# A change to a kernel

A Trainium2 kernel in raw Bass. Each change is traced through the code before it is run; then its result is given, and at the end why.

## The inputs

From the reference program:

~~~python
D_MODEL = 1024
BATCH = 1
SEQ = 1024
DEPTH = 1
HEAD_DIM = 64
Q_BLOCK = 128
EPS = 1e-6
A_HEADS = 8
A_W = A_HEADS * HEAD_DIM
B_HEADS = 8
B_W = B_HEADS * HEAD_DIM
B_Q_RANK = 256
B_KV_RANK = 128
IDX_HEADS = 8
IDX_DIM = 32
IDX_TOPK_MAX = 256
C_GROUPS = ((128, 1), (512, 4), (2048, 16))
C_HEADS_PER_GROUP = 4
C_HEADS = C_HEADS_PER_GROUP * len(C_GROUPS)
C_W = C_HEADS * HEAD_DIM
IN_WIDTHS = (A_W, A_W, A_W, A_HEADS, A_W,
             B_Q_RANK, B_KV_RANK, IDX_DIM, IDX_HEADS, B_W,
             C_W, C_W, C_W, C_W,
             D_MODEL, D_MODEL, D_MODEL)
D_IN = sum(IN_WIDTHS)
kernel_name = "hybrid_fox_dsa_dilated_gated"
F32 = jnp.float32
_drawn_inputs = setup_inputs
def setup_inputs(seed: int = 0) -> dict:
    key = jax.random.key(seed)
    ks = jax.random.split(key, 16)
    nrm = lambda k, shape, fan_in: jax.random.normal(k, shape, F32) * (fan_in ** -0.5)
    return {
        "x": jax.random.normal(ks[0], (BATCH, SEQ, D_MODEL), F32),
        "norm_g": 1.0 + 0.05 * jax.random.normal(ks[1], (DEPTH, D_MODEL), F32),
        "w_in": nrm(ks[2], (DEPTH, D_MODEL, D_IN), D_MODEL),
        "b_forget": 1.0 + 0.5 * jax.random.normal(ks[3], (DEPTH, A_HEADS), F32),
        "g_cq": 1.0 + 0.05 * jax.random.normal(ks[4], (DEPTH, B_Q_RANK), F32),
        "w_uq": nrm(ks[5], (DEPTH, B_Q_RANK, B_W), B_Q_RANK),
        "w_uq_idx": nrm(ks[6], (DEPTH, B_Q_RANK, IDX_HEADS * IDX_DIM), B_Q_RANK),
        "g_ckv": 1.0 + 0.05 * jax.random.normal(ks[7], (DEPTH, B_KV_RANK), F32),
        "w_ukv": nrm(ks[8], (DEPTH, B_KV_RANK, 2 * HEAD_DIM), B_KV_RANK),
        "w_a": nrm(ks[9], (DEPTH, A_W, D_MODEL), A_W),
        "w_b": nrm(ks[10], (DEPTH, B_W, D_MODEL), B_W),
        "w_c": nrm(ks[11], (DEPTH, C_W, D_MODEL), C_W),
        "w_o": nrm(ks[12], (DEPTH, D_MODEL, D_MODEL), D_MODEL),
        "final_g": 1.0 + 0.05 * jax.random.normal(ks[13], (D_MODEL,), F32),
    }
def setup_inputs(seed=0):
    import zlib
    import numpy as np
    out = dict(_drawn_inputs(seed))
    spreads = {}
    factors = {'g_ckv': 6.884}
    for name, (base, spread) in spreads.items():
        noise = np.random.default_rng([zlib.crc32(name.encode()), seed]).standard_normal(out[name].shape)
        drawn = base * np.exp(spread * noise) if base else spread * noise
        out[name] = __import__('jax').numpy.asarray(drawn.astype(out[name].dtype))
    for name, factor in factors.items():
        out[name] = (out[name] * factor).astype(out[name].dtype)
    return out
~~~

## The kernel

This version passes the check below. Parts that the changes do not touch are left out, as marked.

~~~python
from contextlib import ExitStack
import numpy as np
import concourse.bass as bass
from concourse import mybir
P = 128
D = 1024
T = 1024
KC = D // P
TB = T // P
HALF = 512
HD = 64
A_HEADS, B_HEADS, C_HEADS, IDX_HEADS = 8, 8, 12, 8
# ... lines 13 to 23 left out
COL, at = {}, 0
# ... lines 25 to 30 left out
ACTF = mybir.ActivationFunctionType
# ... lines 32 to 34 left out
RATE_B = 0.84
# ... lines 36 to 38 left out
SHARES = 3
PW = 432
NCH = {"a": 4, "b": 4, "c": 6}
def c_slope(h):
    return float(np.float32(2.0 ** (-8.0 * (h + 1) / C_HEADS)))
def build_plan():
    plan, uses, blocks = [], [0] * 4, []
    count = {"ring": 0, "tp": 0, "hs": 0, "S": 0, "L": 0, "unit": 0, "z": 0, "zt": 0, "qk": 0}
    tiles, unit_of_tp, units_seen, last_split = {}, [], [], {}
# ... lines 48 to 50 left out
    def ring():
        count["ring"] += 1
        return use(2 + count["ring"] % 2)
    def nxt(name, n=1):
        count[name] += n
        return count[name] - n
    def step(kind, **kw):
        plan.append((kind, kw))
        return kw
# ... lines 60 to 77 left out
    def tile_pieces(kind, c, src, chunks=KC, parts=1, **kw):
        u = [use(0), use(1)]
        tiles[kind, c] = u
# ... lines 81 to 95 left out
        for base in range(0, chunks, 4):
            nk = min(4, chunks - base)
            last = base + nk == chunks
# ... lines 99 to 116 left out
    def pump(pieces):
        waiting = len(soon)
        owed[0] += pieces
        while owed[0] >= 1 and fill:
            owed[0] -= 1
            flush_later()
            try:
                next(fill[0])
            except StopIteration:
                fill.pop(0)
                owed[0] += 1
                continue
            while waiting and soon:
                waiting -= 1
                soon.pop(0)()
        while waiting and soon:
            waiting -= 1
            soon.pop(0)()
        if not fill:
            owed[0] = 0.0
    def flush():
        while fill:
            pump(1)
        flush_later()
        flush_soon()
    picking = [("bit", n) for n in range(32)] + [("bound", 0), ("above", 0), ("above", 1), ("count", 0), ("equal", 0), ("equal", 1)]
    picking += [(kind, i) for i in range(2, TB) for kind in ("ties", "mask")]
    def pick():
# ... lines 145 to 191 stand in the diff
            if x["br"] == "b" and s == 0:
                next(fill[0])
                owed[0] = 0.5
# ... lines 195 to 209 stand in the diff
                    flush()
                    fill.extend(qkv(br, ch + 1) if ch + 1 < NCH[br] else after())
            def v_turns(ch=ch):
# ... lines 213 to 228 stand in the diff
        for half in range(2):
            step("share_turn", br=br, half=half, use=ring())
    def merge(br):
        n = NCH[br]
        early = EARLY if br == "a" else 0
        for c in range(early, n):
            for piece, _ in enumerate(tile_pieces("z" + br, c, "h", br=br)):
# ... lines 236 to 255 left out
    def turn_back(half, parts, free=None):
# ... lines 257 to 294 left out
    for parts in ((0, 1), (2, 3)):
# ... lines 296 to 357 left out
    assert not picking
    step("phase", name="a")
    attend("a", lambda: [tile_pieces("ea", c, "h") for c in range(EARLY)] + [merge("a")])
    step("phase", name="b")
# ... lines 362 to 368 stand in the diff
    fill.append(merge("b"))
    flush()
    step("phase", name="o")
    first_wo = len(blocks)
    for half in range(2):
        for cc in range(KC):
            blocks.append(dict(kind="wo", nk=4, c=cc, half=half))
# ... lines 376 to 387 left out
    plan = ordered
    return plan, blocks, dict(unit_of_tp=unit_of_tp, units=units_seen, tiles=tiles, first_wo=first_wo)
def hybrid_layer_kernel(nc, x, norm_g, w_in, b_forget, g_cq, w_uq, w_uq_idx, g_ckv, w_ukv, w_a, w_b, w_c, w_o, final_g,
                        out):
    plan, blocks, info = build_plan()
    tiles, units = info["tiles"], info["units"]
    with ExitStack() as ctx:
        def sb(name, shape, dt=F32, es=ctx):
# ... lines 396 to 401 left out
        def at(kib, name, shape, dt=F32):
            with ExitStack() as es:
                if kib:
                    sb(name + "_below", [P, int(kib * 256)], F32, es)
                return sb(name, shape, dt, es)
# ... lines 407 to 422 left out
        Y = {"c": at(0, "yc", [P, 6, T]), "a": at(0, "ya", [P, 4, T]), "b": at(64, "yb", [P, 4, T])}
# ... lines 424 to 426 left out
        def by_turns(tiles, channels):
            return [tiles[ch % len(tiles)] for ch in range(channels)]
        k_c = [hi_lo(k, f"kc{k}") for k in (16, 88, 80)]
        Q = {"c": by_turns([hi_lo(k, f"qc{k}") for k in (24, 36)], NCH["c"]),
             "a": by_turns([hi_lo(k, f"qa{k}") for k in (80, 16)], NCH["a"])}
        K = {"c": [k_c[0], k_c[1], k_c[0], k_c[1], k_c[2],
                   (at(64, "kc_high", [P, T], F32R)[:], at(72, "kc_low", [P, T], F32R)[:])],
             "a": by_turns([hi_lo(k, f"ka{k}") for k in (88, 56)], NCH["a"])}
# ... lines 435 to 441 stand in the diff
        bits, cand, keep, pos, val, thr, over, above, carry, need = (state[:, i, :] for i in range(10))
        pos, val, thr, over, need = (t.bitcast(F32) for t in (pos, val, thr, over, need))
        bmc = at(62, "bmc", [P, 2, 2 * P])
        negc = [at(k, f"negc{k}", [P, T]) for k in (64, 48, 52)]
        khb, qb, srow = at(80, "khb", [P, 2, T], F32R), at(88, "qb", [P, 2, 2, HALF], F32R), at(76, "srow", [P, T])
        statT, natS = at(24, "statT", [8, 3, T]), at(36, "natS", [P, TB, 3, 2, 4])
# ... lines 448 to 464 left out
        share_b = sb("share_b", [P, SHARES, HALF])
        ident = sb("ident", [P, P])
        tri_b = sb("tri_b", [P, P], BF16)
# ... lines 468 to 474 left out
        den = wnat
        top8 = sb("top8", [P, 8])
        nmax = sb("nmax", [P, 8])
        ssq = sb("ssq", [P, TB])
# ... lines 479 to 484 stand in the diff
        banks8 = [slot[0][:, 0:HALF], slot[0][:, HALF:T], slot[1][:, 0:HALF], slot[1][:, HALF:T],
                  bank[2][:], bank[3][:], bank[0][:], bank[1][:]]
        qb_dram = nc.dram_tensor("qb_scratch", [B_HEADS // 2, P, T], F32, kind="Internal").ap()
        kb_dram = nc.dram_tensor("kb_scratch", [P, 2, T], F32R, kind="Internal").ap()
        vb_dram = nc.dram_tensor("vb_scratch", [P, TB, HD], F32, kind="Internal").ap()
        share_dram = {br: nc.dram_tensor(f"share_scratch_{br}", [C_HEADS, T], F32, kind="Internal").ap() for br in "cab"}
        cum_dram = nc.dram_tensor("cum_scratch", [A_HEADS, T], F32, kind="Internal").ap()
# ... lines 492 to 498 left out
        bank_full = [sem(f"bank_full{i}") for i in range(4)]
        bank_free = [sem(f"bank_free{i}") for i in range(4)]
        slot_full, slot_free, logit_ready = sem("slot_full"), sem("slot_free"), sem("logit_ready")
# ... lines 502 to 511 left out
        cum_stored, negc_in = sem("cum_stored"), [sem(f"negc_in{i}") for i in range(4)]
# ... lines 513 to 518 left out
        bias_ready = sem("bias_ready")
# ... lines 520 to 529 left out
        def full(eng, u):
            eng.wait_ge(bank_full[u[0]], u[1] + 1)
        def freed(eng, u):
            eng.wait_ge(bank_free[u[0]], u[1] + 1)
        def claim(pe, u):
            if u[1]:
                pe.wait_ge(bank_free[u[0]], u[1])
# ... lines 537 to 545 left out
        def block_done(eng, n):
            if blocks[n]["last"]:
                full(eng, blocks[n]["done"])
            else:
                eng.wait_ge(w_used, sum(not b["last"] for b in blocks[:n + 1]))
        loads, arrived = [], [0] * RAW
        for n, b in enumerate(blocks):
            rows = slice(b.get("base", 0) * P, (b.get("base", 0) + b["nk"]) * P)
            kind, c = b["kind"], b["c"]
            def cols(w, col, width=P):
# ... lines 556 to 584 left out
        def logit_bias(u, hh):
            if u["br"] == "a":
                return negc[(2 * u["ch"] + hh) % 4][:, 0:u["W"]]
            if u["br"] == "b":
                return score_of(u["b"])
            return bmc[:, hh, 0:P] if u["ch"] // 2 == 2 else bmc[:, hh, 2 * P - u["W"]:2 * P]
        def stats_of(u, hh):
            if u["br"] == "c":
                h4 = 2 * (u["ch"] % 2) + hh
                return stat[:, u["ch"] // 2, u["b"], 0, h4:h4 + 1], stat[:, u["ch"] // 2, u["b"], 1, h4:h4 + 1]
            k, h = (u["L"] + hh) % 8, 2 * u["ch"] + hh
# ... lines 596 to 603 stand in the diff
        for kind, a in plan:
            steps.setdefault(kind, []).append(a)
        last_low = {"w" + br: max(z["hs"] for z in steps["z_split"] if z["br"] == br) + 1 for br in "cab"}
        mix_base = {"a": 0, "b": 2 * KC}
        b_low = max(r["hs"] for r in steps["back"] if r["part"] < 3) + 1
        last_S, last_pv, last_logit = {}, {}, {}
        for u in units:
            last_S[u["br"], u["ch"]] = last_slot(u)
            last_pv[u["br"], u["ch"]] = u["pv"]
            last_logit[u["br"], u["ch"]] = u["L"] + 1
        last_share_c = [a["zn"] for a in steps["z_product"] if a["br"] == "c"][-1]
        first_share_a = next(a["k"] for a in steps["share"] if a["br"] == "a")
        units_c = [u for u in units if u["br"] == "c"]
        stat_uses = [a["use"] for a in steps["stat_turn"]]
        def turned_room(eng, grp):
            if grp["tp"] >= PTS:
                full(eng, info["unit_of_tp"][grp["tp"] - PTS]["pv"])
# ... lines 621 to 634 left out
        def _(sp):
# ... lines 636 to 641 left out
            for j in range(4):
                for at_col, name, width in ((0, "cq", 384), (384, "kidx", 40), (424, "fa", 8)):
                    w = w_in[0, 2 * j * P:(2 * j + 2) * P, COL[name]:COL[name] + width].rearrange("(k p) c -> p k c", p=P)
                    sp.dma_start(pw_raw[:, 2 * j:2 * j + 2, at_col:at_col + width], w).then_inc(nat_in[j], 16)
# ... lines 646 to 666 left out
        def _(pool):
            g = nc.gpsimd
            chain = [0]
            def then(ins):
                chain[0] += 1
                ins.then_inc(pool_consts, 1)
                pool.wait_ge(pool_consts, chain[0])
# ... lines 674 to 701 left out
            for kind, a in plan:
                if kind == "phase":
# ... lines 704 to 714 left out
                    if a["name"] == "c":
                        bias = b_forget[0].rearrange("(o h) -> o h", o=1).to_broadcast([P, A_HEADS])
# ... lines 717 to 813 left out
        def _(pe):
# ... lines 815 to 819 left out
            for kind, a in plan:
# ... lines 821 to 878 left out
                elif kind == "gate_sums":
                    pe.wait_ge(gates_ready, 1)
                    for half, u in enumerate(a["u"]):
# ... lines 882 to 884 left out
                        ins.then_inc(bank_full[u[0]], 1)
                elif kind == "b_k":
                    pe.wait_ge(pw_low, 3)
                    for th, u in enumerate(a["u"]):
                        claim(pe, u)
                        ts = slice(th * HALF, (th + 1) * HALF)
                        split_product(bank[u[0]][:], ukv_hl[:, 0, 0:2, :], ukv_hl[:, 1, 0:2, :], ckv_hl[:, 0, ts],
                                      ckv_hl[:, 1, ts], True, True).then_inc(bank_full[u[0]], 1)
                elif kind == "b_v":
# ... lines 894 to 899 left out
                    ins.then_inc(bank_full[u[0]], 1)
                elif kind in ("b_q", "i_q"):
# ... lines 902 to 906 left out
                    ts, cols = slice(th * HALF, (th + 1) * HALF), slice(a["c"] * P, (a["c"] + 1) * P)
# ... lines 908 to 910 left out
                    ins.then_inc(bank_full[u[0]], 1)
                elif kind == "i_dots":
# ... lines 913 to 915 left out
                    if a["S"] >= 2:
                        pe.wait_ge(slot_free, a["S"] - 1)
# ... lines 918 to 920 left out
                    for i in a["rows"]:
                        W = (i + 1) * P
                        for c0 in range(0, W, HALF):
                            c1 = min(W, c0 + HALF)
# ... lines 925 to 927 left out
                    ins.then_inc(slot_full, 1)
                elif kind == "v_turn":
# ... lines 930 to 936 left out
                    ins.then_inc(bank_full[a["use"][0]], 1)
                elif kind == "logits":
                    br, W = a["br"], a["W"]
                    if br != "b" and a["b"] == 0:
                        for w in "qk":
                            for u in tiles[w + br, a["ch"]]:
# ... lines 943 to 947 left out
                        pe.wait_ge(slot_free, last_slot(a) - 1)
                    if br == "b":
                        tq = slice(a["b"] % 4 * P, (a["b"] % 4 + 1) * P)
                        qt, kt, first = (qb[:, a["b"] // 4, 0, :], qb[:, a["b"] // 4, 1, :]), (khb[:, 0, :], khb[:, 1, :]), 0
# ... lines 952 to 981 stand in the diff
                        first = a["b"] // 2 * 2
# ... lines 983 to 994 stand in the diff
                        pe.wait_ge(slot_free, units_c[-1]["S"] + 1)
                    for j in range(4):
                        b = 4 * a["half"] + j
                        ins = pe.transpose(bank[a["use"][0]][0:8, j * P:(j + 1) * P],
                                           stat[:, a["g"], b].rearrange("p a h -> p (a h)"), ident[:])
                    ins.then_inc(bank_full[a["use"][0]], 1)
                elif kind == "stat_back":
# ... lines 1002 to 1008 left out
                    ins.then_inc(bank_full[a["use"][0]], 1)
                elif kind == "share_turn":
# ... lines 1011 to 1018 left out
                    ins.then_inc(bank_full[a["use"][0]], 1)
                elif kind == "final":
                    pe.wait_ge(slot_free, a["S"])
                    for half in range(2):
# ... lines 1023 to 1026 left out
                        for cc, tb in order:
# ... lines 1028 to 1030 left out
                            if half == 0 and cc == 0 and tb >= 4:
                                b = (2, 3, 0, 1)[tb - 4]
                                pe.wait_ge(bank_free[b], a["uses"][b])
# ... lines 1034 to 1044 left out
        def _(act):
# ... lines 1046 to 1048 left out
            def then(ins):
                chain[0] += 1
                ins.then_inc(act_chain, 1)
                act.wait_ge(act_chain, chain[0])
# ... lines 1053 to 1071 left out
            for kind, a in plan:
# ... lines 1073 to 1079 left out
                elif kind == "x_norm":
# ... lines 1081 to 1083 left out
                    first, last = a["blocks"]
# ... lines 1085 to 1137 left out
                elif kind == "gate_sums":
                    for half, u in enumerate(a["u"]):
                        full(act, u)
                        A(f_cum[:, half * HALF:(half + 1) * HALF], bank[u[0]][0:A_HEADS, :], ACTF.Copy,
                          scale=-1.0).then_inc(bank_free[u[0]], 1)
# ... lines 1143 to 1146 left out
                elif kind == "b_v":
                    u = a["u"][0]
                    full(act, u)
                    A(v_st[:].rearrange("p b d -> p (b d)"), bank[u[0]][:], ACTF.Copy).then_inc(bank_free[u[0]], 1)
                elif kind == "q_split":
                    ch, half = a["ch"], a["half"]
                    act.wait_ge(qb_in[half], 16 * (ch + 1))
                    A(qb[:, half, 0, :], qb[:, half, 1, :].bitcast(F32), ACTF.Copy).then_inc(q_high, 1)
                elif kind in ("b_q", "i_q"):
                    c, th, u = a["c"], a["th"], a["u"]
                    if kind == "b_q":
# ... lines 1158 to 1161 left out
                        dst, scale, done_sem = bq_raw[:], qs[:, c:c + 1], bank_free[u[0]]
                    else:
                        if c:
                            act.wait_ge(kv_spilled, 32)
                        dst, scale, done_sem = iq_hl[c][:, 0, :], 1.0, high_ready
                    full(act, u)
                    A(dst[:, th * HALF:(th + 1) * HALF], bank[u[0]][:], ACTF.Copy, scale=scale).then_inc(done_sem, 1)
                elif kind == "i_dots":
                    act.wait_ge(slot_full, a["S"] + 1)
                    if a["n"] >= RELUS:
                        act.wait_ge(relu_used, a["n"] - RELUS + 1)
                    W = sum((i + 1) * P for i in a["rows"])
                    A(relu_t[:, a["n"] % RELUS, 0:W], slot[a["S"] % 2][:, 0:W], ACTF.Relu).then_inc(slot_free, 1)
                elif kind in ("qc", "qa", "kc", "ka", "vc", "va"):
                    br, what, th = kind[1], kind[0], a["th"]
                    if what == "v" and a["c"] and th == 0:
                        full(act, tiles["V" + br, a["c"] - 1, 1])
                    elif kind == "vc" and th == 0:
                        act.wait_ge(kv_spilled, 32)
                    elif what != "v" and a["c"] >= 2 and th == 0:
                        act.wait_ge(slot_full, last_S[br, a["c"] - 2] + 1)
                    elif br == "a" and a["c"] == 0 and th == 0:
                        act.wait_ge(slot_full, last_S["c", NCH["c"] - (1 if what == "v" else 2)] + 1)
# ... lines 1185 to 1193 left out
                    if what == "v":
                        ins.then_inc(bank_free[th], 1)
                    else:
                        ins.then_inc(qk_high, 1)
                elif kind == "v_turn":
# ... lines 1199 to 1202 left out
                    A(V[br][a["ch"] % 2][:, 4 * a["half"]:4 * a["half"] + 4, :].rearrange("p b c -> p (b c)"), bank[a["use"][0]][:],
                      ACTF.Copy).then_inc(bank_free[a["use"][0]], 1)
                elif kind == "logits":
                    if a["br"] == "c" and a["b"] == 0:
                        g = a["ch"] // 2
                        if a["ch"]:
                            act.wait_ge(logit_ready, last_logit["c", a["ch"] - 1] + 1)
                        else:
                            act.wait_ge(pool_consts, 12)
                        m = band if g < 2 else pairs
                        for hh in range(2):
                            A(bmc[:, hh, 0:m.shape[1]], m, ACTF.Copy,
# ... lines 1215 to 1227 stand in the diff
                    for grp in u["groups"][a["groups"]]:
                        b = grp["use"][0]
                        n = len(grp["parts"])
                        full(act, grp["use"])
                        turned_room(act, grp)
                        A(PT[u["br"]][:, grp["tp"] % PTS, 0:n, :].rearrange("p c q -> p (c q)"), bank[b][:, 0:n * P],
                          ACTF.Copy).then_inc(bank_free[b], 1)
# ... lines 1235 to 1241 stand in the diff
                    elif br == "c" and ch // 2 == 1:
# ... lines 1243 to 1249 stand in the diff
                        W = P * (j + 3)
                        A(idle_out[:, 0:W], score_of(j + 2), ACTF.Sign, bias=cand[:, j:j + 1].bitcast(F32), scale=-1.0,
                          accum_out=val[:, j:j + 1]).then_inc(act_counted, 1)
                        counted += 1
                        act.wait_ge(act_counted, counted)
                elif kind == "stat_turn":
                    if a["half"] == 0:
                        full(act, a["use"])
                        y, src = stat_rows(a)
                        A(y, src, ACTF.Copy).then_inc(bank_free[a["use"][0]], 1)
                elif kind == "stat_back":
                    full(act, a["use"])
                    A(natS[:].rearrange("p i g a h -> p (i g a h)"), bank[a["use"][0]][:, 0:TB * 24],
                      ACTF.Copy).then_inc(bank_free[a["use"][0]], 1)
                    act.wait_ge(share_diff, 1)
                    A(eS[:], eS[:], ACTF.Exp).then_inc(share_exp, 1)
                elif kind == "share_turn":
                    full(act, a["use"])
                    n = C_HEADS if a["br"] == "c" else A_HEADS
                    A(share_rows[a["br"]][0:n, a["half"] * HALF:(a["half"] + 1) * HALF], bank[a["use"][0]][0:n, :],
                      ACTF.Copy).then_inc(share_rows_full, 1)
                    act.wait_ge(share_rows_full, 2 * "cab".index(a["br"]) + a["half"] + 1)
                    act.sem_inc(bank_free[a["use"][0]], 1)
                elif kind == "z":
                    br, c, th = a["br"], a["c"], a["th"]
                    full(act, a["u"][th])
                    if a["held"] is not None:
                        act.wait_ge(low_ready, a["held"] + 1)
                    A(tm[:, 2 * th, :], bank[th][:], ACTF.Tanh, scale=0.5).then_inc(z_tanh, 1)
                elif kind == "z_early":
# ... lines 1280 to 1284 left out
                    A(tm_early[:, th, :], bank[th][:], ACTF.Tanh, scale=0.5).then_inc(z_tanh, 1)
                elif kind == "z_split":
                    th = a["th"]
                    act.wait_ge(z_mul, a["zn"] + 1)
                    A(YH[a["br"]][:, a["c"], th * HALF:(th + 1) * HALF], tm[:, 2 * th + 1, :], ACTF.Copy).then_inc(high_ready, 1)
                elif kind == "g":
# ... lines 1291 to 1298 left out
                    A(gate_of(br, c, th), bank[th][:], ACTF.Tanh, scale=0.5).then_inc(bank_free[th], 1)
                elif kind == "m_split":
# ... lines 1301 to 1304 left out
                    A(hs[:, 0, cc, :], mT[:, cc, :], ACTF.Copy, scale=0.25).then_inc(m_high, 1)
                elif kind == "final":
                    for cc in range(KC):
                        if cc >= KC - 2:
                            A(hs[:, 0, cc, :], mT[:, cc, :], ACTF.Copy, scale=0.25).then_inc(m_high, 1)
# ... lines 1310 to 1312 left out
                    for b in range(TB):
                        act.wait_ge(o_free, b + 1)
                        A(junk_o[:, 0:HALF], xo[b][:, 0:HALF], ACTF.Square, accum_out=top8[:, b:b + 1]).then_inc(o_ssq_first, 1)
                        act.wait_ge(res_ready, b + 1)
                        A(junk_o[:, HALF:D], xo[b][:, HALF:D], ACTF.Square, accum_out=ssq[:, b:b + 1]).then_inc(o_ssq, 1)
# ... lines 1318 to 1322 left out
        def _(dve):
# ... lines 1324 to 1326 left out
            def then(ins):
                chain[0] += 1
                ins.then_inc(dve_chain, 1)
                dve.wait_ge(dve_chain, chain[0])
# ... lines 1331 to 1343 left out
            def next_bit(n):
                if n == 0:
                    dve.wait_ge(pool_causal, PICKS)
                    for j in range(PICKS):
                        W = P * (j + 3)
# ... lines 1349 to 1362 left out
            def count(j, op):
                W = P * (j + 3)
# ... lines 1365 to 1373 left out
            for kind, a in plan:
# ... lines 1375 to 1382 left out
                elif kind == "x_norm":
# ... lines 1384 to 1387 left out
                    first, last = a["blocks"]
# ... lines 1389 to 1439 left out
                elif kind == "x_turn":
# ... lines 1441 to 1447 left out
                    ins.then_inc(bank_free[b], 1)
# ... lines 1449 to 1455 left out
                elif kind == "gates":
                    dve.wait_ge(bias_in, 16)
                    v.tensor_tensor(f_sum[:], fnat, f_bias[:, 0:1, :].to_broadcast([P, TB, A_HEADS]), ALU.add).then_inc(
# ... lines 1459 to 1462 left out
                elif kind == "gate_sums":
                    for u in a["u"]:
                        freed(dve, u)
                    v.tensor_tensor_scan(f_cum[:], f_cum[:], f_cum[:], 0.0, ALU.add, ALU.max).then_inc(cum_ready, 1)
                elif kind in ("qc", "kc", "qa", "ka"):
# ... lines 1468 to 1474 left out
                    v.scalar_tensor_tensor(to, src, SCALE if kind[0] == "q" else 1.0, was.bitcast(F32),
                                           ALU.mult, ALU.subtract).then_inc(bank_free[th], 1)
                elif kind == "b_k":
# ... lines 1478 to 1481 left out
                    for th, u in enumerate(a["u"]):
                        dve.wait_ge(low_ready, a["hs"] + th + 1)
                        dve.sem_inc(bank_free[u[0]], 1)
# ... lines 1485 to 1489 left out
                elif kind == "i_q":
# ... lines 1491 to 1495 left out
                    dve.sem_inc(bank_free[u[0]], 1)
                elif kind == "i_dots":
                    dve.wait_ge(slot_free, a["S"] + 1)
# ... lines 1499 to 1501 left out
                    for i in a["rows"]:
                        W, w = (i + 1) * P, wnat[:, i, a["h"]:a["h"] + 1]
# ... lines 1504 to 1506 left out
                        else:
                            ins = v.scalar_tensor_tensor(score_of(i), part, w, score_of(i), ALU.mult, ALU.add)
                        to += W
                    ins.then_inc(relu_used, 1)
                    if a["h"] == IDX_HEADS - 1:
                        dve.wait_ge(relu_used, a["n"] + 1)
                        dve.sem_inc(score_done, len(a["rows"]))
                elif kind == "logits":
                    for hh in range(2):
                        slope = 2.0 ** (-(2 * a["ch"] + hh + 1)) if a["br"] == "b" else 1.0
                        s, o = slot_of(a, hh)
                        dve.wait_ge(slot_full, s + 1)
                        if a["br"] == "a" and a["b"] == 0:
                            dve.wait_ge(negc_in[(2 * a["ch"] + hh) % 4], 16 * (a["ch"] // 2 + 1))
                        if a["br"] == "c" and a["b"] == 0:
                            dve.wait_ge(bias_ready, 2 * a["ch"] + hh + 1)
                        if a["br"] == "a":
                            diagonal = o[:, a["W"] - P:a["W"]]
                            then(v.tensor_tensor(diagonal, diagonal, tri_b[:], ALU.add))
                        v.tensor_tensor_reduce(o, o, logit_bias(a, hh), -slope, 0.0, ALU.add, ALU.min,
                                               stats_of(a, hh)[0]).then_inc(logit_ready, 1)
                elif kind == "bit":
                    next_bit(a["n"])
                    dve.wait_ge(cand_ready, a["n"] + 1)
                    for j in range(PICKS):
                        if j not in BY_ACT:
                            then(count(j, ALU.is_lt))
                elif kind == "bound":
                    next_bit(32)
                    then(v.tensor_scalar(above, bits, 0xFFFF, None, ALU.bitwise_and))
                    then(v.tensor_scalar(above, above, 1.0, None, ALU.add))
# ... lines 1538 to 1560 left out
                elif kind == "ties":
                    i, j, W = a["n"], a["n"] - 2, P * (a["n"] + 1)
# ... lines 1563 to 1566 left out
                elif kind == "mask":
                    i, j, W = a["n"], a["n"] - 2, P * (a["n"] + 1)
# ... lines 1569 to 1573 left out
                elif kind == "stat_turn":
                    if a["half"] == 1:
                        full(dve, a["use"])
                        y, src = stat_rows(a)
                        v.tensor_copy(y, src).then_inc(bank_free[a["use"][0]], 1)
                elif kind == "stat_back":
                    freed(dve, a["use"])
                    nm = [natS[:, :, g, 0, :] for g in range(3)]
                    dn = [natS[:, :, g, 1, :] for g in range(3)]
# ... lines 1583 to 1682 left out
def kernel(**inputs):
# ... lines 1684 to 1689 left out
    for name in _INS:
        a = _np.ascontiguousarray(inputs[name])
        arrays[f"in_{name}_dram"] = a
        args.append(nc.dram_tensor(f"in_{name}_dram", a.shape, _mybir.dt.from_np(a.dtype), kind="ExternalInput").ap())
    for i, (shape, dtype) in enumerate(_OUTS):
        dt = _mybir.dt.from_np(_np.dtype(dtype))
        args.append(nc.dram_tensor(f"out_{i}_dram", shape, dt, kind="ExternalOutput").ap())
# ... lines 1697 to 1699 left out
~~~

## The check

Each version is built for the chip and then run in the instruction-level simulator with its race detector on. The run must end, and the outputs must be finite and agree with the reference within bounds. A version can fail by a data race, a semaphore race, a deadlock, NaN or inf, wrong values, a read of memory that it has not written, or a refusal by the build. The simulator fills memory that was never written with NaN and refuses most reads of bytes that still belong to an earlier tile.

## Change 1, to the kernel above

~~~diff
--- before.py
+++ after.py
@@ -145,47 +145,56 @@
         if picking:
             kind, n = picking.pop(0)
             step(kind, n=n)
-    def pair_run(units, before, rate):
-        n = len(units)
+    def pair_run(runs, before, rate):
+        n = len(runs)
         defer[0] = True
         for s in range(n + 2):
             for f in before.get(s, []):
                 f()
             def logits():
-                x = units[s]
-                x["slots"] = 2 if x["W"] > HALF else 1
-                x.update(S=nxt("S", x["slots"]), L=nxt("L", 2), unit=nxt("unit"))
-                units_seen.append(x)
-                plan.append(("logits", x))
-            def turn(x, groups):
-                for g in x["groups"][groups]:
+                run, wide = runs[s], sum(x["W"] for x in runs[s])
+                slots = 2 if wide > HALF else 1
+                first_S, col = nxt("S", slots), 0
+                for x in run:
+                    x.update(slots=slots, S=first_S, L=nxt("L", 2), unit=nxt("unit"), col=col, last=x is run[-1],
+                             held=runs[s - 1][0] if s else None)
+                    col += x["W"]
+                    units_seen.append(x)
+                    plan.append(("logits", x))
+            def turn(run, groups):
+                for g in run[0]["groups"][groups]:
                     g.update(use=ring(), tp=nxt("tp"))
-                    unit_of_tp.append(x)
-                step("turn", unit=x, groups=groups)
-            between = s < n and s >= 1 and units[s - 1]["W"] > HALF
+                    unit_of_tp.append(run[0])
+                step("turn", unit=run[0], groups=groups)
+            between = 1 <= s < n and runs[s - 1][0]["slots"] == 2
             if s < n and not between:
                 logits()
             if s >= 2:
-                units[s - 2]["pv"] = ring()
-                plan.append(("pv", units[s - 2]))
+                pv = ring()
+                for x in runs[s - 2]:
+                    x["pv"] = pv
+                    plan.append(("pv", x))
             if 1 <= s <= n:
-                x = units[s - 1]
-                parts = [(hh, c) for hh in range(2) for c in range(x["W"] // P)]
-                x["groups"] = [dict(parts=parts[g0:g0 + 4]) for g0 in range(0, len(parts), 4)]
+                parts = [(x["b"], hh, c) for x in runs[s - 1] for hh in range(2) for c in range(x["W"] // P)]
+                groups = [dict(parts=parts[g0:g0 + 4]) for g0 in range(0, len(parts), 4)]
+                for x in runs[s - 1]:
+                    x["groups"] = groups
                 if between:
-                    turn(x, slice(0, 2))
+                    turn(runs[s - 1], slice(0, 2))
                     logits()
-                    turn(x, slice(2, None))
+                    turn(runs[s - 1], slice(2, None))
                 else:
-                    turn(x, slice(0, None))
+                    turn(runs[s - 1], slice(0, None))
             if s < n:
-                plan.append(("exp", units[s]))
-                if units[s]["br"] == "c" and s % 2 == 1:
+                for x in runs[s]:
+                    plan.append(("exp", x))
+                if runs[s][0]["br"] == "c":
                     pick()
-            x = units[min(s, n - 1)]
+            x = runs[min(s, n - 1)][-1]
+            many = len(runs[min(s, n - 1)])
             if s < n and x["br"] == "a" and x["ch"] == NCH["a"] - 1 and x["b"] in (5, 6):
                 step("q_split", ch=0, half=x["b"] - 5)
-            if s < n and x["br"] == "b" and x["ch"] and x["b"] == 2:
+            if s < n and x["br"] == "b" and x["ch"] and x["b"] == 1:
                 step("q_split", ch=x["ch"], half=1)
             if s < n and x["br"] == "b" and x["ch"] + 1 < NCH["b"] and x["b"] == 6:
                 step("q_split", ch=x["ch"] + 1, half=0)
@@ -195,15 +204,15 @@
             elif x["br"] != "b" and s >= n:
                 pump(1 if s == n else 0)
             elif x["br"] == "a" and x["ch"] == NCH["a"] - 1:
-                pump(1 if x["b"] >= 3 else 0)
+                pump(1 + (x["b"] == 3) * 0 if x["b"] >= 3 else 0)
             elif x["br"] == "c" and x["ch"] in (0, NCH["c"] - 1):
-                pump(1.25 if x["ch"] == 0 else 1.375)
+                pump(many * (1.25 if x["ch"] == 0 else 1.375))
             else:
-                pump(2 * rate)
+                pump(many * 2 * rate)
             flush_later()
         defer[0] = False
     def attend(br, after):
-        units, before = [], {}
+        runs, before = [], {}
         for ch in range(NCH[br]):
             def next_fill(ch=ch):
                 if br != "c" or ch:
@@ -213,16 +222,20 @@
                 for half in range(2):
                     tiles["V" + br, ch, half] = ring()
                     step("v_turn", br=br, ch=ch, half=half, use=tiles["V" + br, ch, half])
-            at = len(units)
+            at = len(runs)
             before.setdefault(at, []).append(next_fill)
             before.setdefault(at + 1, []).append(v_turns)
             if br == "a":
                 for h in range(2 * ch, 2 * ch + 2) if ch else ():
-                    before.setdefault(at - 7 + 2 * (h % 2), []).append(lambda h=h: step("gate_row", h=h))
+                    before.setdefault(at - 5 + 2 * (h % 2), []).append(lambda h=h: step("gate_row", h=h))
             for b in range(TB):
                 W = {0: P * min(b + 1, 2), 1: P * (b % 2 + 1), 2: P}[ch // 2] if br == "c" else P * (b + 1)
-                units.append(dict(br=br, ch=ch, b=b, W=W))
-        pair_run(units, before, 0.8)
+                x = dict(br=br, ch=ch, b=b, W=W)
+                if b % 2 and (br == "c" or b < 4):
+                    runs[-1].append(x)
+                else:
+                    runs.append([x])
+        pair_run(runs, before, 0.8)
     def qkv(br, ch, parts=1):
         return [tile_pieces(w + br, ch, "h", parts=parts) for w in "qkv"]
     def share_turns(br):
@@ -362,7 +375,8 @@
     defer[0] = True
     next(fill[0])
     share_turns("a")
-    pair_run([dict(br="b", ch=ch, b=b, W=(b + 1) * P) for ch in range(NCH["b"]) for b in range(TB)], {}, RATE_B)
+    pair_run([[dict(br="b", ch=ch, b=b, W=(b + 1) * P) for b in bs] for ch in range(NCH["b"])
+              for bs in ((0, 1), (2, 3), (4,), (5,), (6,), (7,))], {}, RATE_B)
     share_turns("b")
     flush()
     step("phase", name="b_merge")
@@ -435,7 +449,7 @@
         V = {"c": [at(k, f"vc{k}", [P, TB, P]) for k in (32, 44)], "a": [at(k, f"va{k}", [P, TB, P]) for k in (68, 24)],
              "b": at(96, "vb", [P, TB, HD])}
         VT = {"c": at(48, "vtc", [P, T]), "a": at(72, "vta", [P, T])}
-        PR = {"c": at(52, "pc", [P, 2, 2 * P]), "a": at(28, "pa", [P, 2, T]), "b": at(32, "pb", [P, 2, T])}
+        PR = {"a": at(28, "pa", [P, 2, T]), "b": at(32, "pb", [P, 2, T])}
         PT = {"c": at(54, "ptc", [P, 4, 4, P]), "a": at(36, "pta", [P, 4, 4, P]), "b": at(40, "ptb", [P, 4, 4, P])}
         idle_out, ties = at(96, "idle_out", [P, T], BF16), at(96, "ties", [P, T], F16)
         idle_out8, state = at(71, "idle_out8", [P, 6 * P], U8), at(71.75, "state", [P, 10, PICKS], I32)
@@ -479,6 +493,7 @@
         rstd = sb("rstd", [P, 3, TB])
         qs = sb("qs", [P, B_HEADS // 2])
         negc.insert(1, negc_rows)
+        PR["c"] = share_b[:, 0:2, :]
         fg, junk_o, last_gate = score[:, 0:D], score[:, D:2 * D], score[:, 2 * D:3 * D]
         bank = [psum(f"bank{i}", HALF) for i in range(4)]
         slot = [psum(f"slot{i}", T) for i in range(2)]
@@ -596,8 +611,8 @@
             return nmax[:, k:k + 1], den[:, u["b"], h:h + 1]
         def slot_of(u, hh):
             if u["slots"] == 2:
-                return u["S"] + hh, slot[(u["S"] + hh) % 2][:, 0:u["W"]]
-            return u["S"], slot[u["S"] % 2][:, hh * HALF:hh * HALF + u["W"]]
+                return u["S"] + hh, slot[(u["S"] + hh) % 2][:, u["col"]:u["col"] + u["W"]]
+            return u["S"], slot[u["S"] % 2][:, hh * HALF + u["col"]:hh * HALF + u["col"] + u["W"]]
         def last_slot(u):
             return u["S"] + u["slots"] - 1
         steps = {}
@@ -952,30 +967,34 @@
                     else:
                         tq, qt, kt = slice(a["b"] * P, (a["b"] + 1) * P), Q[br][a["ch"]], K[br][a["ch"]]
                         first = first_key(a)
-                    for c0 in range(0, W, HALF):
-                        c1 = min(W, c0 + HALF)
+                    edges = [0] + [e - a["col"] for e in range(HALF, T, HALF) if a["col"] < e < a["col"] + W] + [W]
+                    for c0, c1 in zip(edges, edges[1:]):
                         for n, (qp, kp) in enumerate(((0, 0), (0, 1), (1, 0))):
                             for hh in range(2):
                                 rows = slice(HD * hh, HD * hh + HD)
                                 ins = pe.matmul(slot_of(a, hh)[1][:, c0:c1], qt[qp][rows, tq],
                                                 kt[kp][rows, first + c0:first + c1], start=n == 0, stop=n == 2)
-                                if n == 2 and c1 == W and (hh or a["slots"] == 2):
+                                if n == 2 and c1 == W and a["last"] and (hh or a["slots"] == 2):
                                     ins.then_inc(slot_full, 1)
                 elif kind == "turn":
                     u = a["unit"]
                     pe.wait_ge(slot_free, last_slot(u) + 1)
+                    col = {x["b"]: x["col"] for x in units if (x["br"], x["ch"]) == (u["br"], u["ch"])}
                     for grp in u["groups"][a["groups"]]:
                         claim(pe, grp["use"])
-                        for j, (row, c) in enumerate(grp["parts"]):
+                        for j, (b, row, c) in enumerate(grp["parts"]):
+                            at_col = col[b] + c * P
                             ins = pe.transpose(bank[grp["use"][0]][:, j * P:(j + 1) * P],
-                                               PR[u["br"]][:, row, c * P:(c + 1) * P], ident[:])
+                                               PR[u["br"]][:, row, at_col:at_col + P], ident[:])
                         ins.then_inc(bank_full[grp["use"][0]], 1)
                 elif kind == "pv":
-                    for grp in a["groups"]:
-                        freed(pe, grp["use"])
-                    if a["br"] != "b":
-                        freed(pe, tiles["V" + a["br"], a["ch"], 1])
-                    claim(pe, a["pv"])
+                    if a["col"] == 0:
+                        for grp in a["groups"]:
+                            freed(pe, grp["use"])
+                        if a["br"] != "b":
+                            freed(pe, tiles["V" + a["br"], a["ch"], 1])
+                        claim(pe, a["pv"])
+                    out = slice(a["b"] % 2 * P, a["b"] % 2 * P + P)
                     n = a["W"] // P
                     first = a["b"] + 1 - n
                     if a["br"] == "c" and a["ch"] // 2 == 1:
@@ -983,12 +1002,13 @@
                     at_part = {part: (grp["tp"] % PTS, j) for grp in a["groups"] for j, part in enumerate(grp["parts"])}
                     for c in range(n):
                         for hh in range(2):
-                            t, j = at_part[hh, c]
+                            t, j = at_part[a["b"], hh, c]
                             cols = slice(HD * hh, HD * hh + HD)
                             values = V["b"][:, c, :] if a["br"] == "b" else V[a["br"]][a["ch"] % 2][:, first + c, cols]
-                            ins = pe.matmul(bank[a["pv"][0]][cols, 0:P], values, PT[a["br"]][:, t, j, :],
+                            ins = pe.matmul(bank[a["pv"][0]][cols, out], values, PT[a["br"]][:, t, j, :],
                                             start=c == 0, stop=c == n - 1)
-                    ins.then_inc(bank_full[a["pv"][0]], 1)
+                    if a["last"]:
+                        ins.then_inc(bank_full[a["pv"][0]], 1)
                 elif kind == "stat_turn":
                     claim(pe, a["use"])
                     if a["g"] == 0 and a["half"] == 0:
@@ -1215,13 +1235,13 @@
                               scale=float(np.float32(c_slope(2 * a["ch"] + hh)) * np.float32(C_GROUPS[g][1]))
                               ).then_inc(bias_ready, 1)
                 elif kind == "exp":
-                    if a["unit"]:
-                        full(act, units[a["unit"] - 1]["groups"][-1]["use"])
+                    if a["held"] is not None:
+                        full(act, a["held"]["groups"][-1]["use"])
                     for hh in range(2):
                         act.wait_ge(logit_ready, a["L"] + hh + 1)
                         mx, dn = stats_of(a, hh)
-                        ins = A(PR[a["br"]][:, hh, 0:a["W"]], slot_of(a, hh)[1], ACTF.Exp, bias=mx, scale=-1.0, accum_out=dn)
-                        if hh or a["slots"] == 2:
+                        ins = A(PR[a["br"]][:, hh, a["col"]:a["col"] + a["W"]], slot_of(a, hh)[1], ACTF.Exp, bias=mx, scale=-1.0, accum_out=dn)
+                        if a["last"] and (hh or a["slots"] == 2):
                             ins.then_inc(slot_free, 1)
                 elif kind == "turn":
                     u = a["unit"]
@@ -1235,7 +1255,7 @@
                 elif kind == "pv":
                     br, ch, b = a["br"], a["ch"], a["b"]
                     full(act, a["pv"])
-                    y, src = Y[br][:, ch, :], bank[a["pv"][0]][:, 0:P]
+                    y, src = Y[br][:, ch, :], bank[a["pv"][0]][:, b % 2 * P:b % 2 * P + P]
                     if br == "c" and ch // 2 == 2:
                         y = y.rearrange("q (u c) -> q c u", c=16)[:, 2 * b:2 * b + 2, :]
                         src = src.rearrange("q (c u) -> q c u", c=2)
@@ -1243,7 +1263,9 @@
                         y = y.rearrange("q (x r) -> q r x", r=4)[:, b // 2, (b % 2) * P:(b % 2 + 1) * P]
                     else:
                         y = y[:, b * P:(b + 1) * P]
-                    A(y, src, ACTF.Copy).then_inc(bank_free[a["pv"][0]], 1)
+                    ins = A(y, src, ACTF.Copy)
+                    if a["last"]:
+                        ins.then_inc(bank_free[a["pv"][0]], 1)
                 elif kind == "bit":
                     act.wait_ge(cand_ready, a["n"] + 1)
                     for j in BY_ACT:
~~~

### Trace

1. The hunks in order.
   - `pair_run` takes runs of one or two blocks. New fields are `col`, `last`, `held`, and shared `groups` and `pv`.
   - The pick moves to each c run, `q_split` half 1 moves to b == 1, and pump counts scale by `many`.
   - `attend` pairs blocks (all of c; 0-3 of a), and `gate_row` moves to `at - 5`.
   - Branch b is paired as (0,1), (2,3), 4, 5, 6, 7.
   - `PR["c"]` moves from 52 KiB to `share_b[:, 0:2, :]`.
   - `slot_of` adds `col`, and PE logits uses `edges` and `a["last"]`.
   - `turn` uses a column map. `pv` claims at col 0, writes at `b % 2 * P`, and increments on `last`.
   - ACT `exp` waits on `held`, and ACT `pv` reads the bank at `b % 2 * P` and frees on `last`.

2. Widths. c group 0 is 128+256 = 384, then 256+256 = 512. Group 1 is 384 and group 2 is 512 or less. All take one slot, with hh at column 0 or 512. Branch a or b (0,1) is 384, one slot. (2,3) is 384+512 = 896, two slots. Block 7 is 1024, two slots. No run exceeds 1024 columns.

3. Does a matmul cross a bank? Block 3 has col 384 and W 512, so `384 < 512 < 896` gives edges [0,128,512], meaning slot columns 384:512 and 512:896. Block 2 gives [0,384]. Block 7 gives [0,512,1024]. In a one-slot run col + W is at most 512, so no edge is needed. Each piece stays in one bank.

4. Does `start` harm a neighbour? The Trainium skill's PSUM page says a first matmul clears the written bits of the whole bank in its quadrants, but not the data. Block 2 finishes its three passes before block 3 starts at column 384, and the (0:128) piece of block 3 ends before the next piece begins. No partial sum is open. In `pv`, block 0 ends at c == n-1 before block 1 writes columns 128:256, and the hh halves lie in separate quadrants. Closed.

5. Slot counts. A one-slot run with S=0 gives one `slot_full`, at hh 1 of the last unit. A two-slot run gives one per hh, at its last piece. DVE waits S+1 or S+2, so it reads a slot only after the whole run is written there. `exp` increments `slot_free` by the same rule. For a run (0,1) at S followed by (2,3) at S+1 and S+2, PE waits `last_slot - 1` = S+1 frees, meaning the first run's exp. That exp waits for the transposes of the run before, already issued on PE. After a two-slot run, the next logits follow `turn(0:2)`, which itself waits for both slots to be freed. No cycle forms. The guard around this wait is left out.

6. `nmax` has 8 columns. A pair takes 4. DVE can write run s only when `slot_free` has passed run s-2, so runs s-1 and s hold 8 live columns at most. It fits exactly. Runs with two slots are gated more tightly.

7. Transposes. Run (2,3) gives 6+8 = 14 parts, so 4 groups; block 7 gives 16 parts, 4 groups; a c run gives at most 8, so 2 groups. The tensor has 4 turned slots. `turned_room` waits for the `pv` of tp-4, which belongs to run s-2 or earlier and is issued before this turn. `unit_of_tp` names run[0], whose `pv` use is shared; its `bank_full` arrives only on `last`. `at_part[b, hh, c]` matches the new keys. Closed.

8. `pv` bank. PE claims at col 0, which is always the first unit of a run. ACT waits for the shared full on both units, and increments `bank_free` once, after its second read. Single blocks 4-7 have col 0 and last true, and write at 0 or 128 as ACT reads. Counts agree.

9. `held`. At s=0 it is None, so the first a and b runs lose the old wait. Can exp then overwrite live memory? `PR["a"]` at 28-36 KiB lies over c query and value tiles. Exp waits `logit_ready`, DVE waits `slot_full`, and PE issued all c `pv` work before these logits. The Trainium skill's TensorE page says matmuls complete in program order. Phase b closes the same way. Elsewhere `held` names the run before, whose last transpose is the last reader of PR.

10. `PR["c"]` in `share_b`: [P,2,512] fp32 holds col + W up to 512. Every byte read by `turn` was written by `exp`, since col plus c*P covers exactly each unit's W. Shares of c enter only after `share_turn`, which PE runs after the c turns. The loading line and any earlier scratch use of `share_b` are left out.

11. Picks. Before, 48 c units with odd s gave 24; now 24 runs give 24. The assertion sees the same total. Pumps: 8 x 1.6 = 12.8 per channel against 4 x 3.2 in c channels 1 to 4, equal. `v_turn` at `at + 1` precedes `pv` at `at + 2`; only 3.2 pieces are drawn before it, and value pieces come last. `q_split` at b == 1 matches, because `x` is the run's last unit; b == 2 would never match. Half 1 is first needed at block 4, two runs later. Gate rows at `at - 5` and `at - 3` fall inside the preceding channel of 6 runs.

12. Do DVE and ACT share a bank unordered? DVE issues x0 hh0, x0 hh1, x1 hh0, x1 hh1. ACT may run exp of x0 hh0 on columns 0:128 once `logit_ready` has L+1, while DVE works x1 hh0 on columns 128:384 of the same bank. No wait holds DVE. Before, one-slot units put hh0 and hh1 in separate banks. The bytes are disjoint, so no value is exchanged, but the Trainium skill's PSUM page warns that two engines on one bank and quadrant collide on the chip even at disjoint columns. Whether the check treats ACT against DVE on disjoint columns as a conflict is not shown by these lines. PE writes neither bank in that time (step 5).

13. Weighing. Counts, columns, groups and reuse all close. The one real exposure is step 12: exp of x0 beside the DVE reduction of x1 in one bank. The riskiest byte-level access is exp into `share_b`, closed by `full(act, a["held"]["groups"][-1]["use"])`. Since no overlapping bytes go unordered, the forecast leans towards a pass, with a bank conflict as the main alternative.

Verdict before the run: it passes the check (chance of passing: 60 in 100).

### Result

The version failed with a data race.

~~~text
PsumBankConflict: PSUM bank conflict (core 0): Activation READ(slot0) and the earlier DVE WRITE(slot0) both use PSUM bank 4, partitions 0-31, and nothing orders them: the earlier instruction is DVE instruction #186 and engine Activation is only synchronized with DVE instructions through #183.
Prior Instruction I-13408 : DVE TENSOR_TENSOR_REDUCE_ADD_MIN wait:S[slot_full]>=41 out=[dt.float32@slot0_set+128:[[1024, 128], [1, 256]], dt.float32@c_tables_set+392:[[576, 128], [1, 1]]] in=[dt.float32@slot0_set+128:[[1024, 128], [1, 256]], dt.float32@bmc_set:[[512, 128], [1, 256]], 0, -1] isa_opcode=174 verify=True op_name=TENSOR_TENSOR_REDUCE_ADD_MIN rd1_en=True subdim=0 shape=CustomDveShape.TTSS imm2=0.0 row=1 perf_max=0 stateful=False 
Current Instruction I-10297 : ACT Activation wait:S[logit_ready]>=1 out=[dt.float32@share_b_set:[[1536, 128], [1, 128]], dt.float32@c_tables_set+388:[[576, 128], [1, 1]]] in=[dt.float32@slot0_set:[[1024, 128], [1, 128]], dt.float32@c_tables_set+384:[[576, 128], [1, 1]], -1, 0] func=ActivationFunctionType.Exp 
~~~

## Trying a fix

Step 12 found it: the Activation's `logit_ready>=1` covers block 0, hh 0, while DVE #186 reduces block 1, hh 0, at `slot0_set+128`, width 256, both in bank 4. Each `exp` must wait for its hh's reduction in the run's last unit, two-slot runs included.

~~~diff
--- before.py
+++ after.py
@@ -155,8 +155,8 @@
                 run, wide = runs[s], sum(x["W"] for x in runs[s])
                 slots = 2 if wide > HALF else 1
-                first_S, col = nxt("S", slots), 0
+                first_S, col, run_L = nxt("S", slots), 0, count["L"] + 2 * len(run) - 2
                 for x in run:
                     x.update(slots=slots, S=first_S, L=nxt("L", 2), unit=nxt("unit"), col=col, last=x is run[-1],
-                             held=runs[s - 1][0] if s else None)
+                             held=runs[s - 1][0] if s else None, run_L=run_L)
                     col += x["W"]
                     units_seen.append(x)
@@ -1239,5 +1239,5 @@
                         full(act, a["held"]["groups"][-1]["use"])
                     for hh in range(2):
-                        act.wait_ge(logit_ready, a["L"] + hh + 1)
+                        act.wait_ge(logit_ready, a["run_L"] + hh + 1)
                         mx, dn = stats_of(a, hh)
                         ins = A(PR[a["br"]][:, hh, a["col"]:a["col"] + a["W"]], slot_of(a, hh)[1], ACTF.Exp, bias=mx, scale=-1.0, accum_out=dn)
~~~

For a first c run the waits become 3 and 4, so both reductions in each bank precede its first exp. All logits of a run precede its exps in the plan, and `slot_full` already covers the whole run, so no wait cycle forms. Single-block runs keep their counts. The remaining risk is a second fault hidden by this early stop, in `share_b` reuse, left-out guards or the shifted `gate_row`; a pass remains likelier. Chance of passing: 72 in 100.

The patched version passed the check.

The run confirms that waiting on `run_L` orders the pair, and the check found no second fault under its inputs; the patched version was not run on a chip. The patch cures the fault and keeps the pairing. It gives up the overlap of a first unit's `exp` with its partner's reductions, except that the `exp` of hh 0, which waits for `run_L + 1`, may still run beside the partner's reduction of hh 1 in another bank. "Must wait" is too strong: a DVE wait for that `exp` would order the pair too.

## Why change 1 failed

The Trainium skill's PSUM page decides the case: two engines may not access one bank and quadrant at the same time, even at disjoint columns. In the passing kernel a one-slot unit made one reduction per bank, a two-slot unit had a slot for each hh, and `slot_free` held back the next user of the slot.

A chip is at risk when the two overlap: for such a pair the page reports error 1004 and wrong reads, while a write that collides only with a read landed intact.

The trace in hindsight. Step 12 found the pair and then let it go: "Whether the check treats ACT against DVE on disjoint columns as a conflict is not shown by these lines". The same step cites the page that settles the hazard on the chip. Step 13 then weighed overlapping bytes, "Since no overlapping bytes go unordered", which is the wrong unit for PSUM: bank and quadrant decide.

Step 2 is right that the run fits one slot, but that fit is what puts two units into one bank. Step 3 checked only that single matmuls stay inside a bank. By the same reading, blocks 2 and 3 of branches a and b share a bank, at columns 0:384 and 384:512. The failing run stopped before it reached them; the patched version orders them by the same wait. The counts in steps 5, 8 and 11 hold.

To carry over. When a change packs two work units into one PSUM bank, check for each pair of engines that every access by one to that bank and quadrant is ordered, before or after, against every access by the other, not only against those to the unit's own columns.
